# A change to a kernel

A Trainium2 kernel in raw Bass. Each change is traced through the code before it is run; then its result is given, and at the end why.

## The inputs

From the reference program:

~~~python
D_MODEL = 1024
BATCH = 1
SEQ = 512
DEPTH = 2
DEC_BATCH = 8
DEC_SEQ = 8
PAST_LEN = 4096
PAGE_SIZE = 128
EXPAND = 2
D_MIX = EXPAND * D_MODEL
D_SSD = D_MIX // 2
D_RET = D_MIX // 4
D_POOL = D_MIX // 4
SSD_HEAD_DIM = 64
SSD_HEADS = D_SSD // SSD_HEAD_DIM
SSD_GROUPS = 2
SSD_HPG = SSD_HEADS // SSD_GROUPS
SSD_STATE = 128
CONV_WIDTH = 4
CONV_DIM = D_SSD + 2 * SSD_GROUPS * SSD_STATE
SSD_CHUNK = 128
RET_HEADS = 8
RET_HEAD_DIM = D_RET // RET_HEADS
RET_CHUNK = 128
ROPE_BASE = 10000.0
POOL_WINDOWS = (2, 4, 8, 16)
POOL_GROUPS = len(POOL_WINDOWS)
POOL_GROUP_DIM = D_POOL // POOL_GROUPS
POOL_BUF = max(POOL_WINDOWS) - 1
EPS = 1e-6
IN_SIZES = (D_SSD, CONV_DIM, SSD_HEADS, D_RET, D_RET, D_RET, D_RET, D_POOL, D_POOL)
D_IN_PROJ = sum(IN_SIZES)
kernel_name = "hymba_style_ssd_retention_pool_decoder_step"
_drawn_inputs = setup_inputs
def setup_inputs(seed: int = 0) -> dict:
    key = jax.random.key(seed)
    ks = jax.random.split(key, 20)
    f32 = jnp.float32
    nrm = lambda k, s: jax.random.normal(k, s, f32)
    x_prompt = nrm(ks[0], (BATCH, SEQ, D_MODEL))
    x_sample = nrm(ks[1], (DEC_BATCH, DEC_SEQ, D_MODEL))
    state_ssm = 0.1 * nrm(ks[2], (DEPTH, DEC_BATCH, SSD_HEADS, SSD_HEAD_DIM, SSD_STATE))
    state_conv = nrm(ks[3], (DEPTH, DEC_BATCH, CONV_WIDTH - 1, CONV_DIM))
    state_ret = 0.1 * nrm(ks[4], (DEPTH, DEC_BATCH, RET_HEADS, RET_HEAD_DIM, RET_HEAD_DIM))
    state_pool = nrm(ks[5], (DEPTH, DEC_BATCH, POOL_BUF, D_POOL))
    norm_w = 1.0 + 0.02 * nrm(ks[6], (DEPTH, D_MODEL))
    w_in = nrm(ks[7], (DEPTH, D_MODEL, D_IN_PROJ)) * D_MODEL ** -0.5
    conv_w = nrm(ks[8], (DEPTH, CONV_WIDTH, CONV_DIM)) * CONV_WIDTH ** -0.5
    conv_b = 0.02 * nrm(ks[9], (DEPTH, CONV_DIM))
    dt0 = jnp.exp(jax.random.uniform(ks[10], (DEPTH, SSD_HEADS), f32, math.log(1e-3), math.log(1e-1)))
    dt_bias = dt0 + jnp.log(-jnp.expm1(-dt0))
    a_log = jnp.log(jax.random.uniform(ks[11], (DEPTH, SSD_HEADS), f32, 1.0, 16.0))
    d_skip = 1.0 + 0.1 * nrm(ks[12], (DEPTH, SSD_HEADS))
    ssd_norm_w = 1.0 + 0.02 * nrm(ks[13], (DEPTH, D_SSD))
    ret_norm_w = 1.0 + 0.02 * nrm(ks[14], (DEPTH, D_RET))
    pool_w = nrm(ks[15], (DEPTH, POOL_GROUPS, POOL_GROUP_DIM, POOL_GROUP_DIM)) * POOL_GROUP_DIM ** -0.5
    pool_scale = 1.0 + 0.1 * nrm(ks[16], (DEPTH, D_POOL))
    w_out = nrm(ks[17], (DEPTH, D_MIX, D_MODEL)) * D_MIX ** -0.5
    final_norm_w = 1.0 + 0.02 * nrm(ks[18], (D_MODEL,))
    return {"x_prompt": x_prompt, "x_sample": x_sample,
            "state_ssm": state_ssm, "state_conv": state_conv, "state_ret": state_ret, "state_pool": state_pool,
            "norm_w": norm_w, "w_in": w_in, "conv_w": conv_w, "conv_b": conv_b,
            "dt_bias": dt_bias, "a_log": a_log, "d_skip": d_skip,
            "ssd_norm_w": ssd_norm_w, "ret_norm_w": ret_norm_w,
            "pool_w": pool_w, "pool_scale": pool_scale, "w_out": w_out, "final_norm_w": final_norm_w}
def setup_inputs(seed=0):
    import zlib
    import numpy as np
    out = dict(_drawn_inputs(seed))
    spreads = {}
    factors = {'ssd_norm_w': 3.532, 'ret_norm_w': 22.563, 'final_norm_w': 8.461, 'pool_scale': 5.128}
    for name, (base, spread) in spreads.items():
        noise = np.random.default_rng([zlib.crc32(name.encode()), seed]).standard_normal(out[name].shape)
        drawn = base * np.exp(spread * noise) if base else spread * noise
        out[name] = __import__('jax').numpy.asarray(drawn.astype(out[name].dtype))
    for name, factor in factors.items():
        out[name] = (out[name] * factor).astype(out[name].dtype)
    return out
~~~

## The kernel

This version passes the check below. Parts that the changes do not touch are left out, as marked.

~~~python
from contextlib import ExitStack
import numpy as np
import concourse.bass as bass
from concourse import mybir
F32 = mybir.dt.float32
F32R = mybir.dt.float32r
ALU = mybir.AluOpType
ACT = mybir.ActivationFunctionType
P = 128
DEPTH = 2
D_MODEL = 1024
SEQ = 512
NB, NT = 8, 8
SMP = NB * NT
TOK = SEQ + SMP
HALF = TOK // 2
KT = D_MODEL // P
HEADS = 16
# ... lines 19 to 36 left out
U_GRET = U_POOL + 4
U_GPOOL = U_GRET + RP
U_Z = U_GPOOL + 4
# ... lines 40 to 48 stand in the diff
Y_AT = {0: (0, 1, 2), 1: (3, 4, 5), 2: (6, 7)}
RAW = 2
STRIPS = 4
# ... lines 52 to 69 left out
PHALO = PB + SEQ + NB * (PB + NT)
# ... lines 71 to 76 left out
def table_places():
    at, n = {}, 0
    for name, w in (("ident", P), ("blk", P), ("causal", P), ("smask", SMP), ("bmask", 2), ("bpair", NB // 2),
                    ("cos", TOK), ("sin", TOK), ("dmask", RH * CH),
                    ("inner", RP * CH), ("edec", RH), ("sedec", RH),
                    ("cdec", RP), ("scdec", RP), ("cnt", 4 * 16), ("fnw", KT)):
        at[name] = (n, w)
# ... lines 84 to 88 left out
        self.eng, self.chain, self.of, self.n, self.last = eng, chain, of, 0, None
    def go(self, ins, signal=None, n=None, layer=None):
        if signal is None:
            self.n += 1
            signal, n = self.chain, self.n
        else:
            signal, n = self.of(signal, n, layer)
        ins.then_inc(signal, 1)
        self.last = (signal, n)
    def settle(self):
        if self.last is not None:
            self.eng.wait_ge(*self.last)
            self.last = None
# ... lines 102 to 105 left out
def trunk(nc: bass.Bass, a):
    with ExitStack() as ctx:
        top = [(nc.sbuf_base + 63) // 64 * 64]
        def place(name, shape, dt=F32, at=None):
            size = 4
            for d in shape[1:]:
                size *= d
            off = top[0] if at is None else at
            t = nc.alloc_sbuf_tensor_at(name, shape, dt, offset=off)
            if at is None:
                top[0] = off + (size + 31) // 32 * 32
                assert top[0] <= nc.sbuf_usable_end, (name, top[0] - nc.sbuf_usable_end)
            return t
        each = {}
        def sem(name, per_layer=0):
            s = ctx.enter_context(nc.semaphore(name))
            each[s.num] = per_layer
            return s
        def counted(now):
            def of(signal, n, layer=None):
                return signal, n + each[signal.num] * (now() if layer is None else layer)
            return of
        hin = place("hin", [P, 2, KT, TOK], F32R)
        w_raw = place("w_raw", [P, RAW, KT, P])
# ... lines 130 to 132 left out
        mix = place("mix", [P, 2, 2, 4, TOK], F32R)
# ... lines 134 to 147 left out
        xbc_two = place("xbc", [P, CONV_CHUNKS, TOK + SMP])
        xbc = xbc_two[:, :, 0:TOK]
        qk_at = top[0]
        qk = place("qk", [P, 2 * RP, TOK])
        x = place("x", [P, KT, TOK], at=qk_at)
        vT = place("vT", [P, RP, TOK])
# ... lines 154 to 156 left out
        cvt = place("conv_out", [P, 2, PHALO])
        tmp = place("tmp", [P, 2, TOK])
        two_at = top[0]
        ssq = place("ssq", [P, TOK])
        rstd = place("rstd", [P, TOK])
# ... lines 162 to 167 left out
        cso = place("conv_state_out", [P, CONV_CHUNKS, 1 + NB, 3])
        pst = place("pool_state", [P, 4, NB, PB])
        pso = place("pool_state_out", [P, 4, 1 + NB, PB])
# ... lines 171 to 179 stand in the diff
        bseq_ = place("b_tok_seq", [P, 2, GROUPS * P])
        el = place("exp_last", [P, HEADS])
        els = place("exp_last_sample", [P, HEADS, NB])
        dt_raw, dt_e, dt_u, dt_l, dt_r, dt_s, dt_v, dt_w, reset = (xbc[0:HEADS, i, :] for i in range(9))
        cum = stk[0:HEADS, 0:TOK]
        ret_sq = (tmp[:, 0, :], tmp[:, 1, :], xbc[:, 8, :], xbc[:, 9, :])
        rstds = (rstd[:, :], ssq[:, :])
        sq_hi = [place(f"branch_square_high_{g}", [P, TOK], F32R, at=xbc_at + 4 * (TOK + SMP) * (8 + g))[:, :]
                 for g in range(GROUPS)]
        sq_lo = [place(f"branch_square_low_{g}", [P, TOK], F32R, at=(halo_at, cvt_at)[g])[:, :] for g in range(GROUPS)]
        z_gate = [halo[:, 0, 0:TOK], halo[:, 1, 0:TOK], cvt[:, 0, 0:TOK], cvt[:, 1, 0:TOK]]
# ... lines 191 to 198 left out
        kwm = [place("k_to_end_seq_0", [P, RP * P], at=masked)[0:SMP, :],
               place("k_to_end_seq_1", [P, RP * P], at=rw + 4 * 3072)[0:SMP, :],
               stk[0:SMP, 0:RP * P], ssq[0:SMP, 0:RP * P]]
        ones_ = place("ones", [P, P])
        ones = ones_[:, :]
        acc = ctx.enter_context(nc.psum_tensor("acc", [P, 2, 2, 512], F32))
        mb = ctx.enter_context(nc.psum_tensor("misc", [P, 4, 512], F32))
# ... lines 206 to 209 left out
        def acc_of(unit):
            return acc[:, unit % 2, :, 0:HALF]
        def halves(ap):
            return ap.rearrange("p (a n) -> p a n", a=2)
        def cols(t):
            return slice(t * CH, t * CH + (CH if t < TILES - 1 else SMP))
        def rows(t):
            return CH if t < TILES - 1 else SMP
        def cols_twice(t):
            return slice(t * CH, (t + 1) * CH)
        def strip(i):
            return slice(32 * i, 32 * (i + 1))
        tab_in = sem("tables_loaded")
# ... lines 223 to 230 stand in the diff
        s_raw = [sem(f"w_loaded_{i}") for i in range(RAW)]
        s_par = sem("params_loaded", 48)
        s_st = sem("small_states_loaded", 32)
        w0_in = sem("first_w_part_loaded")
        w0_hi = sem("first_w_part_high")
        w0_lo = sem("first_w_part_split")
        w_hid = sem("w_high", UNITS)
        w_split = sem("w_split", UNITS)
        proj = sem("projected", UNITS)
# ... lines 240 to 246 stand in the diff
        p_lo = sem("raw_h_split", KT)
        h_full = sem("h_scaled", KT)
        h_hi = sem("h_high", KT)
# ... lines 250 to 345 left out
        def _(sp):
            l = 0
            of = counted(lambda: l)
            def load(unit):
                sp.dma_start(w_raw[:, unit % RAW, :, :], a["w"][unit]).then_inc(s_raw[unit % RAW], 16)
# ... lines 351 to 364 left out
            def beside(l, s):
# ... lines 366 to 374 left out
                if s == 8:
# ... lines 376 to 378 left out
                    sp.dma_start(a["cum"][HEADS * SEQ:].rearrange("(h n) -> h n", h=HEADS),
                                 cum[:, SEQ:TOK]).then_inc(cum_out, 16)
# ... lines 381 to 387 left out
                if s == S_RST - 1:
                    sp.wait_ge(*of(r_s, TILES - 1))
                    for e in range(2):
                        r = slice(e * HD, (e + 1) * HD)
# ... lines 392 to 429 left out
                        sp.dma_start(x[:, 2 * i:2 * i + 2, :], a["x" if l == 0 else "x_kept"][:, 2 * i:2 * i + 2, :])\
                          .then_inc(x_back[i], 16)
# ... lines 432 to 444 stand in the diff
            for l in range(DEPTH):
                if l:
# ... lines 447 to 451 left out
                for u in range(UNITS):
# ... lines 453 to 460 left out
                    if l + 1 < DEPTH and u == U_OUT + 10:
                        sp.wait_ge(*of(y_full, KT))
                        sp.dma_start(vec[:, :], a["vec"][l + 1]).then_inc(vec_in, 16)
                        sp.dma_start(wdt_all[:, :], a["wdt"][l + 1]).then_inc(dt_in, 16)
# ... lines 465 to 468 left out
            for half in range(2):
                c = slice(half * HALF, (half + 1) * HALF)
# ... lines 471 to 475 left out
        def _(pe):
# ... lines 477 to 484 left out
            def products(u, half, k):
                unit = whole(l, u)
                out = acc_of(unit)[:, half, :]
                hi, lo = operands(u, k, slice(half * HALF, (half + 1) * HALF))
# ... lines 489 to 492 left out
            def dt_parts(first, end):
                for half in range(2):
                    for k in range(first, end):
                        if half == 0 and l:
                            pe.wait_ge(*of(x_new, OUT_CHUNKS + k + 1, l - 1))
                        elif half == 0 and k % 2 == 0:
                            pe.wait_ge(*of(s_x[k // 2], 16))
                        r = strip(k % 4)
                        mm = pe.matmul(mb[r, half, 0:HALF], wdt[:, k, :], halves(x[:, k, :])[:, half, :],
# ... lines 502 to 513 stand in the diff
                for step in range(KT + LAG):
                    if step == LAG:
                        dt_parts(2, 4)
# ... lines 517 to 519 left out
                    for u, k in ((1, step - LAG), (0, step)):
# ... lines 521 to 526 left out
                        elif k == (0 if u else KT // 2):
# ... lines 528 to 545 left out
            def project(u, between=None, at=KT - 1, then=None, then_at=KT):
                pe.wait_ge(*of(w_split, u + 1))
                o = u - U_OUT
                if u == 1:
                    pe.wait_ge(*of(x_new, 2 * OUT_CHUNKS, l - 1))
                elif o < 2:
                    pe.wait_ge(*of(evac, u - 1))
                else:
                    pe.wait_ge(*of(x_new, o - 1))
                for half in range(2):
                    for k in range(KT):
                        if half == 0 and u == EARLY:
                            pe.wait_ge(*of(h_lo, k + 1))
                        if half == 0 and o == 0:
                            pe.wait_ge(*of(mix_lo, k + 1))
                        if half == 0 and o == OUT_CHUNKS:
                            pe.wait_ge(*of(y_lo, k + 1))
                        mm = products(u, half, k)
                        if half * KT + k == at and between is not None:
                            between()
                        if half * KT + k == then_at and then is not None:
                            then()
# ... lines 568 to 573 stand in the diff
                pe.wait_ge(*of(sqd, KT, at))
                for half in range(2):
                    mm = pe.matmul(mb[:, 2 + half, 0:HALF], ones, halves(last)[:, half, :], start=False, stop=True)
                mm.then_inc(nsum, 1)
# ... lines 578 to 593 left out
            def ssd_y(t):
# ... lines 595 to 605 left out
                for j in range(PAIRS):
# ... lines 607 to 610 left out
                    for e in range(2):
                        h = 2 * j + e
                        r = slice(e * HD, (e + 1) * HD)
# ... lines 614 to 727 left out
            def ssd_norm_sum(g):
                pe.wait_ge(*of(b_lo, g + 1))
                pe.wait_ge(*of(b_ln, RP))
                for half in range(2):
                    out = mb[:, 2 * g + half, 0:HALF]
                    pe.matmul(out, ones_r[:, :], halves(sq_hi[g])[:, half, :], start=True, stop=False)
                    mm = pe.matmul(out, ones_r[:, :], halves(sq_lo[g])[:, half, :], start=False, stop=True)
                mm.then_inc(b_sum, 1)
            def pool_mm_(g):
# ... lines 737 to 739 left out
                for half in range(2):
                    mm = pe.matmul(dst[:, half, :], pw[:, g, :], halves(vT[:, g, :])[:, half, :],
                                   start=True, stop=True)
                mm.then_inc(pool_mm, 1)
            def project_last():
# ... lines 745 to 750 left out
                def sum_of(half):
                    out = mb[:, 2 + half, 0:HALF]
                    pe.wait_ge(add_half, half + 1)
                    pe.matmul(out, ones, halves(ssq[:, :])[:, half, :], start=True, stop=False)
                    pe.wait_ge(sq_half, 2 * half + 2)
                    pe.matmul(out, ones, halves(tmp[:, (KT - 1) % 2, :])[:, half, :], start=False,
# ... lines 757 to 768 left out
            for i in range(WARM):
                pe.matmul(mb[:, i % 2, 0:P], ones, ones, start=True, stop=True)
            for l in range(DEPTH):
# ... lines 772 to 775 left out
                for u in range(1, UNITS if l + 1 < DEPTH else UNITS - 2):
                    if U_GPOOL + 2 <= u < U_GPOOL + 6:
                        pe.wait_ge(*of(pool_out, u - U_GPOOL - 1))
                    if u == S_RST:
                        project(u, lambda: ret_inter(0), 2, lambda: ret_inter(1), KT + 1)
                    elif S_RST < u <= S_RST + 2:
                        project(u, lambda: ret_sums(u - S_RST - 1))
                    elif u == S_SST:
# ... lines 784 to 786 left out
                        project(u, beside)
                    elif u == S_SST + 1:
                        project(u, lambda: ssd_inter(1))
                        ssd_inter_turn()
                    elif u == S_SST + 2:
                        project(u, lambda: ssd_sums(0, 0))
                    elif u == S_SST + 3:
                        project(u, lambda: ssd_sums(0, 1), 2)
                        ssd_sums(1, 0)
# ... lines 796 to 810 stand in the diff
                        pe.wait_ge(*of(tab_in, 16))
                        pe.wait_ge(*of(stk_ok, 1))
                        for t in range(TILES):
# ... lines 814 to 827 left out
        def _(eng):
# ... lines 829 to 832 left out
            def high(unit):
# ... lines 834 to 836 left out
                go(act(w_hi[:, unit % 2, :, :], w_raw[:, unit % RAW, :, :], ACT.Copy), w_hid, unit + 1, 0)
            def raw_high(j, at):
                go(act(raw_h(0, j), x[:, j, :], ACT.Copy, scale=vec[:, V_NW + j:V_NW + j + 1]), p_hi, j + 1, at)
            def split_y(j):
                eng.wait_ge(*of(y_full, j + 1))
                go(act(hin[:, 0, j, :], xbc[:, j, :], ACT.Copy), y_hi, j + 1)
            def half_high(u):
                for j in (2 * u, 2 * u + 1):
                    eng.wait_ge(*of(h_full, j + 1))
                    go(act(hin[:, 0, j, :], x[:, j, :], ACT.Copy), h_hi, j + 1)
            def square(j, at):
                go(act(tmp[:, j % 2, :], x[:, j, :], ACT.Square), sqd, j + 1, at)
            def rs(src, n):
                go(act(halves(rstd[:, :]), src, ACT.Ln, scale=1.0 / n, bias=eps[:, 0:1]))
                settle()
                return act(rstd[:, :], rstd[:, :], ACT.Exp, scale=-0.5)
            def norm_rstd(at):
                eng.wait_ge(*of(nsum, 1, at))
                go(rs(mb[:, 2:4, 0:HALF], D_MODEL), n_rstd, 1, at)
            def read_out(u):
                src = acc_of(whole(l, u))
                if u < U_CONV:
# ... lines 859 to 862 left out
                    go(act(halves(qk[:, i, :]), src, ACT.Copy, scale=1.0 if i < RP else HD ** -0.5), evac, u + 1)
                elif u < U_GRET:
# ... lines 865 to 868 left out
                    go(act(hb[:, w:w + HALF], src[:, 0, :], ACT.Copy))
                    go(act(hb[:, w + HALF:w + SEQ], src[:, 1, 0:SEQ - HALF], ACT.Copy))
                    go(act(hb[:, w + SEQ:].rearrange("p (b n) -> p b n", b=NB)[:, :, w:],
                           src[:, 1, SEQ - HALF:].rearrange("p (b n) -> p b n", b=NB), ACT.Copy), evac, u + 1)
                elif u < U_GPOOL:
                    go(act(halves(qk[:, RP + u - U_GRET, :]), src, ACT.Silu), evac, u + 1)
                elif u < U_Z:
# ... lines 876 to 878 left out
                    go(act(halves(tmp[:, i % 2, :]), src, ACT.Silu), evac, u + 1)
                else:
# ... lines 881 to 885 left out
                    go(act(halves(z_gate[i % 4]), src, ACT.Silu), evac, u + 1)
# ... lines 887 to 917 left out
            def two_rstd(i, n):
                for q in range(2):
# ... lines 920 to 922 left out
                    go(act(halves(rstds[q]), mb[:, 2 * q:2 * q + 2, 0:HALF], ACT.Ln, scale=1.0 / n, bias=eps[:, 0:1]),
# ... lines 924 to 927 left out
            def ret_slot(t):
                n = rows(t)
                eng.wait_ge(*of(rT, t + 1))
# ... lines 931 to 936 stand in the diff
            for j in range(KT):
# ... lines 938 to 944 stand in the diff
                    high(1)
                if j % 2 == 0:
                    eng.wait_ge(*of(s_x[j // 2], 16))
                raw_high(j, 0)
            for j in range(KT):
                if j >= 2:
                    eng.wait_ge(*of(sq_add, j - 1))
                square(j, 0)
            for l in range(DEPTH):
                for u in range(UNITS if l + 1 < DEPTH else UNITS - 2):
                    if u == S_SST + 1:
                        eng.wait_ge(*of(hs_I, 2))
                        go(act(itok[:, :], mb[:, 2:4, :].rearrange("p a n -> p (a n)"), ACT.Copy), hs_E, 1)
# ... lines 958 to 961 left out
                    if m >= 0:
# ... lines 963 to 967 left out
                        if m >= 2:
                            eng.wait_ge(*of(sq_add, m - 1, l + 1))
                        square(m, l + 1)
                        if l + 1 == DEPTH:
                            settle()
                            go(act(x[:, m, :], x[:, m, :], ACT.Copy, scale=T("fnw")[:, m:m + 1]))
                    if u == 0 and l:
                        norm_rstd(l)
                    if whole(l, u) + 2 < DEPTH * UNITS and not ahead:
# ... lines 977 to 985 stand in the diff
                        t = (u - S_SSD) // 2
                        if t > 0:
# ... lines 988 to 990 left out
                        go(act(btok[:, :, :], mb[:, 3, 0:256].rearrange("p (g n) -> p g n", g=2), ACT.Copy),
# ... lines 992 to 998 left out
                    if u == DT_AT:
                        eng.wait_ge(*of(s_par, 48))
                        eng.wait_ge(*of(dt_ok, 1))
                        go(act(dt_raw, dt_raw, ACT.Identity, bias=hvec[:, 0:1]))
                        settle()
                        go(act(dt_e, dt_raw, ACT.Abs))
# ... lines 1005 to 1015 stand in the diff
                        i = u - U_CONV - 1
                        k = CONV_ORDER[i]
                        eng.wait_ge(*of(halo_used, i + 1))
                        cb = vec[:, V_CB + k:V_CB + k + 1]
                        go(act(xbc[:, k, 0:SEQ], cvt[:, i % 2, 0:SEQ], ACT.Silu, bias=cb))
                        sampled = cvt[:, i % 2, 3 + SEQ:HALO].rearrange("p (b n) -> p b n", b=NB)[:, :, 0:NT]
# ... lines 1022 to 1043 left out
                    if u == S_RL:
                        for i in range(RP):
                            eng.wait_ge(*of(ret_full, i + 1))
                            go(act(mix[:, 1, 0, i, :], qk[:, i, :], ACT.Copy), mix_hi, i + 1)
                    if S_NORM <= u < S_NORM + GROUPS:
                        g = u - S_NORM
                        for j in range(4 * g, 4 * g + 4):
# ... lines 1051 to 1055 left out
                            go(act(tmp[:, j % 2, :], xbc[:, j, :], ACT.Square), b_sq, RP + j + 1)
                        eng.wait_ge(*of(b_add, 4 * g + 4))
                        go(act(sq_hi[g], z_gate[g], ACT.Copy), b_hi, g + 1)
# ... lines 1059 to 1063 left out
            def square_half(m, half):
                eng.wait_ge(x_half, 2 * half + m - (KT - 2) + 1)
                go(act(halves(tmp[:, m % 2, :])[:, half, :], halves(x[:, m, :])[:, half, :], ACT.Square),
                   sq_half, 2 * half + m - (KT - 2) + 1)
                settle()
                go(act(halves(x[:, m, :])[:, half, :], halves(x[:, m, :])[:, half, :], ACT.Copy,
                       scale=T("fnw")[:, m:m + 1]), x_weighted, 2 * half + m - (KT - 2) + 1)
            def rstd_of(half):
                r = halves(rstd[:, :])[:, half, :]
                eng.wait_ge(sum_half, half + 1)
                go(act(r, mb[:, 2 + half, 0:HALF], ACT.Ln, scale=1.0 / D_MODEL, bias=eps[:, 0:1]))
# ... lines 1075 to 1077 left out
            eng.wait_ge(*of(sq_add, KT - 2, DEPTH))
# ... lines 1079 to 1085 left out
        def _(eng):
# ... lines 1087 to 1090 left out
            def split(unit):
                eng.wait_ge(*of(w_hid, unit + 1, 0))
                go(V.tensor_tensor(w_lo[:, unit % 2, :, :], w_raw[:, unit % RAW, :, :],
                                   w_hi[:, unit % 2, :, :].bitcast(F32), ALU.subtract), w_split, unit + 1, 0)
            def raw_low(j, at):
                eng.wait_ge(*of(p_hi, j + 1, at))
                go(V.scalar_tensor_tensor(out=raw_h(1, j), in0=x[:, j, :], scalar=v_(V_NW + j),
                                          in1=raw_h(0, j).bitcast(F32), op0=ALU.mult, op1=ALU.subtract), p_lo, j + 1, at)
            def add_square(j, at):
                eng.wait_ge(*of(sqd, j + 1, at))
                settle()
                if j == 0:
                    go(V.tensor_copy(ssq[:, :], tmp[:, j % 2, :]), sq_add, j + 1, at)
                else:
                    go(V.tensor_tensor(ssq[:, :], ssq[:, :], tmp[:, j % 2, :], ALU.add), sq_add, j + 1, at)
            def read_early(u):
                eng.wait_ge(*of(proj, u + 1))
                eng.wait_ge(*of(n_rstd, 1))
                settle()
                src = acc_of(whole(l, u))
# ... lines 1111 to 1121 stand in the diff
                go(V.tensor_tensor(wdt[:, :, :], wdt[:, :, :], v_(V_NW, KT).unsqueeze(2).to_broadcast([P, KT, DT_W]),
                                   ALU.mult), dt_w_ok, 1, at)
            def scaled(first, end):
                eng.wait_ge(*of(dt_sum, 1))
                for j in range(first, end + 1):
                    if j < end:
                        if l and j % 2 == 0:
                            eng.wait_ge(*of(x_out[j // 2], 16, l - 1))
                        go(V.scalar_tensor_tensor(out=x[:, j, :], in0=x[:, j, :], scalar=v_(V_NW + j),
                                                  in1=rstd[:, :], op0=ALU.mult, op1=ALU.mult), h_full, j + 1)
                    if j > first:
# ... lines 1133 to 1137 left out
            def dt_part(k):
                if k == 0:
                    eng.wait_ge(*of(dt_s1, 1))
                    go(V.tensor_scalar(dt_u, dt_e, 1.0, None, ALU.add), dt_s2, 1)
# ... lines 1142 to 1144 left out
                elif k == 2:
# ... lines 1146 to 1149 left out
                    go(V.scalar_tensor_tensor(out=dt_r, in0=dt_raw, scalar=0.0, in1=dt_r, op0=ALU.max, op1=ALU.add))
                elif k == 3:
                    go(V.tensor_scalar(dt_v, dt_r, na[:, 0:1], -1.0, ALU.mult, ALU.mult))
                    go(V.tensor_copy(stk[32:32 + HEADS, 0:TOK], dt_r))
                    settle()
                    go(V.tensor_tensor_scan(cum, reset, dt_v, 0.0, ALU.mult, ALU.add))
                elif k == 4:
# ... lines 1157 to 1165 left out
                elif k == 6:
                    eng.wait_ge(*of(wl_ok, 1))
                    go(V.tensor_tensor(stk[64:64 + HEADS, 0:TOK], dt_w, dt_r, ALU.mult))
                    settle()
                    go(V.tensor_copy(gm[0:96, 0, :].rearrange("p (a n) -> p a n", a=2), stk[:, SEQ:].unsqueeze(1).to_broadcast([96, 2, SMP])), stk_ok, 1)
            def conv(i):
# ... lines 1172 to 1176 left out
                h, o = halo[:, i % 2, :], cvt[:, i % 2, 0:CVO]
# ... lines 1178 to 1285 left out
            def ssd_decayed(first, end):
                eng.wait_ge(*of(hs_I, first // STRIPS + 1))
# ... lines 1288 to 1391 left out
            def ret_add(q):
# ... lines 1393 to 1395 left out
                go(V.tensor_tensor(st, st, mb[:, :, 0:RP * HD], ALU.add), rs_n, q + 1)
            def pool(i):
# ... lines 1398 to 1400 left out
                bufs = (cvt[:, 0, :], cvt[:, 1, :])
                while w < WINDOWS[i]:
                    dst = bufs[0]
                    settle()
                    go(V.tensor_tensor(dst[:, 2 * w - 1:PHALO], cur[:, 2 * w - 1:PHALO], cur[:, w - 1:PHALO - w],
                                       ALU.add))
                    cur, w, bufs = dst, 2 * w, bufs[::-1]
                settle()
                go(V.tensor_tensor(cur[:, PB:PB + 16], cur[:, PB:PB + 16], T("cnt")[:, i * 16:(i + 1) * 16], ALU.mult))
                settle()
                raw = halo[:, i % 2, :]
                go(V.scalar_tensor_tensor(out=vT[:, i, 0:SEQ], in0=cur[:, PB:PB + SEQ], scalar=1.0 / WINDOWS[i],
                                          in1=raw[:, PB:PB + SEQ], op0=ALU.mult, op1=ALU.subtract))
# ... lines 1414 to 1416 left out
                go(V.scalar_tensor_tensor(out=vT[:, i, SEQ:].rearrange("p (b k) -> p b k", b=NB), in0=seqs(cur),
                                          scalar=1.0 / WINDOWS[i], in1=seqs(raw), op0=ALU.mult, op1=ALU.subtract),
# ... lines 1419 to 1421 left out
            def pool_gate(i):
                eng.wait_ge(*of(pool_mm, i + 1))
                settle()
                go(V.scalar_tensor_tensor(out=halves(vT[:, i, :]), in0=acc_of(whole(l, U_GPOOL + i)), scalar=v_(V_PS + i),
                                          in1=halves(tmp[:, i % 2, :]), op0=ALU.mult, op1=ALU.mult),
                   pool_out, i + 1)
            def ret_out(i):
# ... lines 1429 to 1431 left out
                go(V.scalar_tensor_tensor(out=q, in0=q, scalar=v_(V_RN + i), in1=rstds[i % 2], op0=ALU.mult,
                                          op1=ALU.mult), b_used, i + 1)
                settle()
                go(V.tensor_tensor(q, q, qk[:, RP + i, :], ALU.mult), ret_full, i + 1)
# ... lines 1436 to 1438 left out
            def z_use(i):
                eng.wait_ge(*of(evac, U_Z + i + 1))
                settle()
                go(V.tensor_tensor(xbc[:, i, :], xbc[:, i, :], z_gate[i % 4], ALU.mult), g_z_used, i + 1)
            go(V.memset(pad[:, :], 0.0))
            go(V.memset(stk[:, :], 0.0))
            go(V.memset(ones, 1.0))
# ... lines 1446 to 1448 left out
            for j in range(KT):
                if j == 1:
# ... lines 1451 to 1457 stand in the diff
                if j == 4:
                    split(1)
# ... lines 1460 to 1462 left out
            for l in range(DEPTH):
                for u in range(UNITS if l + 1 < DEPTH else UNITS - 2):
# ... lines 1465 to 1472 left out
                    if o >= 0:
# ... lines 1474 to 1478 left out
                        go(V.tensor_tensor(halves(x[:, m, :]), halves(x[:, m, :]), acc_of(whole(l, u)), ALU.add),
                           x_new, o + 1)
# ... lines 1481 to 1487 stand in the diff
                    if u == UNITS - 4 and l + 1 < DEPTH:
                        dt_weights(l + 1)
# ... lines 1490 to 1493 left out
                            scaled(2 * u, 2 * u + 2)
                    if l == 0 and u == U_Q:
# ... lines 1496 to 1502 stand in the diff
                        dt_part(u - DT_AT)
                    if u == S_STK:
# ... lines 1505 to 1547 left out
                    if S_NORM <= u < S_NORM + GROUPS:
                        g = u - S_NORM
                        for j in range(4 * g, 4 * g + 4):
                            eng.wait_ge(*of(b_sq, RP + j + 1))
                            settle()
                            if j % 4 == 0:
                                go(V.tensor_copy(z_gate[g], tmp[:, j % 2, :]), b_add, j + 1)
                            else:
                                go(V.tensor_tensor(z_gate[g], z_gate[g], tmp[:, j % 2, :], ALU.add), b_add, j + 1)
                        if g == 0:
                            go(V.tensor_copy(ones_r[:, :], ones))
# ... lines 1559 to 1659 left out
def tables():
    f = np.float32
    t = np.zeros((P, TAB_N), f)
    def put(name, v):
        o, w = TAB[name]
        v = np.asarray(v, f).reshape(v.shape[0], w)
        t[:v.shape[0], o:o + w] = v
    i = np.arange(P)
# ... lines 1668 to 1670 left out
    s = np.arange(SMP)
# ... lines 1672 to 1675 left out
    put("bpair", (s[:, None] // NT % 4 == np.arange(NB // 2)[None, :]) * 1.0)
    put("bmask", ((i % SMP)[:, None] // NT == strip_seq) * 1.0)
    pos = np.concatenate([np.arange(SEQ), PAST + s % NT]).astype(f)
    half = HD // 2
    inv = (10000.0 ** (-np.arange(half) / half)).astype(f)
    o = np.tile(rot_order(), 2)
    ang = (pos[None, :] * inv[o % half][:, None]).astype(f)
    put("cos", np.cos(ang.astype(np.float64)))
    put("sin", np.sin(ang.astype(np.float64)) * np.where(o < half, -1.0, 1.0)[:, None])
    lg = np.log1p(-np.exp2(-5.0 - np.arange(RH, dtype=f))).astype(f)
    pair = np.arange(RH).reshape(RP, 2).T.reshape(-1)
    def decay(n, mask, rel):
        d = np.exp((np.maximum(rel, 0).astype(f)[:, None, :] * lg[pair][None, :, None]).astype(f))
        return np.where(mask[:, None, :], d, 0.0)
    put("dmask", decay(P, i[None, :] >= i[:, None], i[None, :] - i[:, None]))
    head = 2 * np.arange(RP)[None, :] + i[:, None] // HD
    put("inner", np.exp(((i + 1).astype(f)[None, None, :] * lg[head][:, :, None]).astype(f)))
    put("edec", np.exp(((CH - 1 - i).astype(f)[:, None] * lg[None, :]).astype(f)))
    put("sedec", np.exp(((NT - 1 - s % NT).astype(f)[:, None] * lg[None, :]).astype(f)))
    put("cdec", np.exp((f(CH) * lg[head]).astype(f)))
    put("scdec", np.exp((f(NT) * lg[head]).astype(f)))
    k = np.arange(16)
    put("cnt", np.tile(np.concatenate([w / np.minimum(k + 1.0, w) for w in WINDOWS])[None, :], (P, 1)))
    return t
def resets():
    col = np.arange(TOK)
    start = np.where(col < SEQ, col % CH == 0, (col - SEQ) % NT == 0)
    return np.tile(np.where(start, 0.0, 1.0)[None, :], (HEADS, 1)).astype(np.float32)
_OUTS = {
    "y": (P, KT, TOK), "ssm_p": (DEPTH, P, HEADS * HD), "ssm_s": (DEPTH, NB, P, HEADS * HD),
# ... lines 1706 to 1708 left out
def lay_out(v):
    v = {k: np.asarray(q) for k, q in v.items()}
    rot = (np.arange(RH)[:, None] * HD + rot_order()[None, :]).reshape(-1)
    w_in, w_out = v["w_in"], v["w_out"]
    z, c, dt, q, k, vv, gr, u, gp, end = np.cumsum([0, 1024, 1536, HEADS, 512, 512, 512, 512, 512, 512])
# ... lines 1714 to 1721 stand in the diff
    w = w.reshape(DEPTH, KT, P, U_OUT, P).transpose(0, 3, 2, 1, 4)
    wo = w_out.reshape(DEPTH, 2, KT, P, OUT_CHUNKS, P)
    wo = np.stack([wo[:, 0], np.roll(wo[:, 1], RP, axis=1)], axis=1)
    wo = [wo[:, 1 - o // OUT_CHUNKS, :, :, o % OUT_CHUNKS].transpose(0, 2, 1, 3) for o in range(2 * OUT_CHUNKS)]
    w = np.concatenate([w, np.stack(wo, axis=1)], axis=1).reshape(DEPTH * UNITS, P, KT, P)
    w = np.concatenate([w, np.zeros((2, P, KT, P), w.dtype)])
    def on_parts(a):
        return a.reshape(DEPTH, -1, P).transpose(0, 2, 1)
    cw = v["conv_w"].reshape(DEPTH, CW, CONV_CHUNKS, P).transpose(0, 3, 2, 1).reshape(DEPTH, P, -1)
    vec = np.concatenate([on_parts(v["norm_w"]), cw, on_parts(v["conv_b"]),
                          on_parts(np.repeat(v["d_skip"], HD, axis=1)), on_parts(v["ssd_norm_w"]),
                          on_parts(v["ret_norm_w"]), on_parts(v["pool_scale"])], axis=2)
    vec = np.concatenate([vec, np.zeros((1, P, V_N), vec.dtype)])
    x = np.concatenate([v["x_prompt"].reshape(SEQ, D_MODEL), v["x_sample"].reshape(SMP, D_MODEL)])
    tab = tables()
    o, n = TAB["fnw"]
    tab[:, o:o + n] = v["final_norm_w"].reshape(KT, P).T
    ret = v["state_ret"][:, :, :, rot_order(), :].reshape(DEPTH, NB, RP, 2, HD, HD)
    return {
        "x": x.T.reshape(KT, P, TOK).transpose(1, 0, 2), "tab": tab, "reset": resets(), "w": w, "wdt": wdt, "vec": vec,
        "hvec": np.stack([v["dt_bias"], v["a_log"]], axis=2), "pw": v["pool_w"].transpose(0, 2, 1, 3),
        "cst": v["state_conv"].reshape(DEPTH, NB, 3, CONV_CHUNKS, P).transpose(0, 4, 3, 1, 2),
        "pst": v["state_pool"].reshape(DEPTH, NB, PB, 4, P).transpose(0, 4, 3, 1, 2),
        "ssm0": v["state_ssm"].reshape(DEPTH, NB, HEADS * HD, P).transpose(0, 1, 3, 2),
        "ret0": ret[:, RET_SEQ_OF].transpose(0, 3, 4, 1, 2, 5).reshape(DEPTH, P, NB, RP, HD),
    }
def taken(r):
    y = r["y"].transpose(1, 0, 2).reshape(D_MODEL, TOK).T
    back = np.argsort(rot_order())
    def ssm(a, n):
        return a.reshape(DEPTH, n, P, HEADS * HD).transpose(0, 1, 3, 2).reshape(DEPTH, n, HEADS, HD, P)
    def ret(a, n):
        a = a.reshape(DEPTH, n, 2, HD, RP, HD).transpose(0, 1, 4, 2, 3, 5).reshape(DEPTH, n, RH, HD, HD)
        return a[:, :, :, back, :]
    def small(a, w):
        return a.transpose(0, 3, 4, 2, 1).reshape(DEPTH, 1 + NB, w, -1)
    conv, pool = small(r["conv_o"], 3), small(r["pool_o"], PB)
    c = np.ascontiguousarray
    return (c(y[:SEQ]).reshape(1, SEQ, D_MODEL), c(y[SEQ:]).reshape(NB, NT, D_MODEL),
# ... lines 1761 to 1763 left out
def program(bacc, arrays):
# ... lines 1765 to 1768 left out
    a["cum"] = nc.dram_tensor("cum_rows", (HEADS * TOK,), F32, kind="Internal").ap()
    a["x_kept"] = nc.dram_tensor("x_kept", (P, KT, TOK), F32, kind="Internal").ap()
# ... lines 1771 to 1779 left out
~~~

## The check

Each version is built for the chip and then run in the instruction-level simulator with its race detector on. The run must end, and the outputs must be finite and agree with the reference within bounds. A version can fail by a data race, a semaphore race, a deadlock, NaN or inf, wrong values, a read of memory that it has not written, or a refusal by the build. The simulator fills memory that was never written with NaN and refuses most reads of bytes that still belong to an earlier tile.

## Change 1, to the kernel above

~~~diff
--- before.py
+++ after.py
@@ -40,9 +40,9 @@
 U_OUT = U_Z + PAIRS
 LAG = 4
 EARLY = 5
-DT_AT = 3
+DT_AT = 4
 DT_W = 32
-WARM = 16
+WARM = 11
 OUT_CHUNKS = D_MODEL // P
 UNITS = U_OUT + 2 * OUT_CHUNKS
 CONV_ORDER = (8, 9, 10, 11, 0, 1, 2, 3, 4, 5, 6, 7)
@@ -171,9 +171,8 @@
         stk = place("stacked", [96, TOK])
         tokv_at = top[0]
         tokv = place("token_vecs", [P, TILES, 96])
-        wdt_all = place("w_dt", [P, KT * DT_W + HEADS], at=tokv_at)
+        wdt_all = place("w_dt", [P, KT * DT_W], at=tokv_at)
         wdt = wdt_all[:, 0:KT * DT_W].rearrange("p (k n) -> p k n", k=KT)
-        fold = wdt_all[:, KT * DT_W:]
         gm = place("scores", [P, GROUPS, CH])
         btok = place("b_tok", [P, GROUPS, P])
         masked = top[0]
@@ -223,8 +222,6 @@
         dt_in = sem("w_dt_loaded", 16)
         dt_w_ok = sem("w_dt_weighted", 1)
         dt_sum = sem("dt_parts_summed", 1)
-        dt_part_ok = sem("dt_parts_read", 1)
-        dt_fold = sem("dt_folded", 1)
         dt_ok = sem("dt_scaled", 1)
         vec_in = sem("layer_vectors_loaded", 16)
         s_x = [sem(f"x_loaded_{i}") for i in range(4)]
@@ -240,7 +237,7 @@
         evac = sem("acc_read", U_OUT)
         x_new = sem("x_updated", 2 * OUT_CHUNKS)
         sqd = sem("squared", KT)
-        sq_add = sem("squares_added", KT - 1)
+        sq_add = sem("squares_added", KT)
         nsum = sem("norm_sum", 1)
         n_rstd = sem("norm_rstd", 1)
         p_hi = sem("raw_h_high", KT)
@@ -432,13 +429,12 @@
             def keep(i):
                 sp.wait_ge(*of(x_new, OUT_CHUNKS + 2 * i + 2, 0))
                 sp.dma_start(a["x_kept"][:, 2 * i:2 * i + 2, :], x[:, 2 * i:2 * i + 2, :]).then_inc(x_out[i], 16)
+            first, rest = slice(0, KT // 2), slice(KT // 2, KT)
             sp.dma_start(vec[:, :], a["vec"][0]).then_inc(vec_in, 16)
+            sp.dma_start(w_raw[:, 0, first, :], a["w"][0][:, first, :]).then_inc(w0_in, 16)
             sp.dma_start(wdt_all[:, :], a["wdt"][0]).then_inc(dt_in, 16)
-            first, rest = slice(0, KT // 2), slice(KT // 2, KT)
-            for i in range(4):
+            for i in range(1, 4):
                 sp.dma_start(x[:, 2 * i:2 * i + 2, :], a["x"][:, 2 * i:2 * i + 2, :]).then_inc(s_x[i], 16)
-                if i == 0:
-                    sp.dma_start(w_raw[:, 0, first, :], a["w"][0][:, first, :]).then_inc(w0_in, 16)
                 if i == 1:
                     sp.dma_start(w_raw[:, 0, rest, :], a["w"][0][:, rest, :]).then_inc(s_raw[0], 16)
                     load(1)
@@ -502,12 +498,6 @@
                                        start=k < 4, stop=k >= 4)
                 if end == KT:
                     mm.then_inc(dt_sum, 1)
-            def dt_folded():
-                pe.wait_ge(*of(dt_part_ok, 1))
-                for half in range(2):
-                    mm = pe.matmul(mb[0:HEADS, half, 0:HALF], fold, halves(cvt[:, 0, 0:TOK])[:, half, :],
-                                   start=True, stop=True)
-                mm.then_inc(dt_fold, 1)
             def project_first():
                 pe.wait_ge(*of(dt_w_ok, 1))
                 dt_parts(0, 2)
@@ -568,6 +558,13 @@
                 mm.then_inc(proj, 1)
             def norm_sum(at):
                 last = tmp[:, (KT - 1) % 2, :]
+                if at:
+                    pe.wait_ge(*of(sq_add, KT, at))
+                    for half in range(2):
+                        mm = pe.matmul(mb[:, 2 + half, 0:HALF], ones, halves(ssq[:, :])[:, half, :],
+                                       start=True, stop=True)
+                    mm.then_inc(nsum, 1)
+                    return
                 pe.wait_ge(*of(sq_add, KT - 1, at))
                 for half in range(2):
                     pe.matmul(mb[:, 2 + half, 0:HALF], ones, halves(ssq[:, :])[:, half, :], start=True, stop=False)
@@ -796,15 +793,13 @@
                     elif u == S_SST + 4:
                         project(u, lambda: ssd_sums(1, 1), KT)
                     elif u == S_NORM + 3:
-                        project(u, lambda: (ssd_norm_sum(0), ssd_norm_sum(1)), 2)
+                        project(u, lambda: (ssd_norm_sum(0), ssd_norm_sum(1)), 4)
                     elif u == S_RN + 2:
                         project(u, lambda: (ret_norm_sum(2), ret_norm_sum(3)), KT + KT // 2)
                     elif U_GPOOL < u < U_GPOOL + 4 and (u - S_SSD) % 2 == 0:
                         project(u, lambda: pool_mm_(u - U_GPOOL - 1))
                     elif u > 1 or l:
                         project(u)
-                    if u == 2:
-                        dt_folded()
                     if U_GPOOL < u < U_GPOOL + 4 and (u - S_SSD) % 2 == 1:
                         pool_mm_(u - U_GPOOL - 1)
                     if u == S_STK:
@@ -931,6 +926,7 @@
                 if t > 0:
                     eng.wait_ge(*of(r_S, t))
                 go(act(vtok[0:n, :], mb[0:n, 3, :], ACT.Copy), r_v, t + 1)
+            eng.dma_start(x[:, 0:2, :], a["x"][:, 0:2, :]).then_inc(s_x[0], 16)
             eng.preload_act_table_set("natural_log_exp_and_others")
             eng.wait_ge(*of(eps_ok, 1))
             eng.wait_ge(*of(vec_in, 16))
@@ -938,7 +934,7 @@
                 if j == 1:
                     eng.wait_ge(w0_in, 16)
                     go(act(w_hi[:, 0, 0:KT // 2, :], w_raw[:, 0, 0:KT // 2, :], ACT.Copy), w0_hi, 1)
-                if j == 2:
+                if j == 4:
                     eng.wait_ge(*of(s_raw[0], 16))
                     go(act(w_hi[:, 0, KT // 2:KT, :], w_raw[:, 0, KT // 2:KT, :], ACT.Copy), w_hid, 1, 0)
                 if j == 4:
@@ -977,9 +973,6 @@
                         high(whole(l, u) + 2)
                     if u == 0 and l == 0:
                         norm_rstd(l)
-                    if u == 0:
-                        eng.wait_ge(*of(dt_sum, 1))
-                        go(act(halves(cvt[:, 0, 0:TOK]), mb[:, 0:2, 0:HALF], ACT.Copy), dt_part_ok, 1)
                     eng.wait_ge(*of(proj, u + 1))
                     even = S_SSD <= u < S_SST and (u - S_SSD) % 2 == 0
                     if even:
@@ -1005,11 +998,11 @@
                         settle()
                         go(act(dt_e, dt_e, ACT.Exp, scale=-1.0), dt_s1, 1)
                         go(act(na[:, :], hvec[:, 1:2], ACT.Exp))
-                    if u == 5:
+                    if u == 6:
                         eng.wait_ge(*of(dt_s2, 1))
                         settle()
                         go(act(dt_l, dt_u, ACT.Ln), dt_s3, 1)
-                    if u == 8:
+                    if u == 9:
                         eng.wait_ge(*of(cum_ok, 1))
                         go(act(dt_w, dt_s, ACT.Exp), wl_ok, 1)
                     if U_CONV < u <= U_POOL:
@@ -1111,11 +1104,14 @@
                 dst = vT[:, u - U_V, :] if u < U_Q else qk[:, u - U_Q, :]
                 go(V.tensor_tensor(halves(dst), src, halves(rstd[:, :]), ALU.mult), evac, u + 1)
             def dt_scaled():
-                eng.wait_ge(*of(dt_fold, 1))
-                eng.wait_ge(*of(n_rstd, 1))
-                settle()
-                go(V.tensor_tensor(halves(dt_raw), mb[0:HEADS, 0:2, 0:HALF], halves(rstd[0:HEADS, :]), ALU.mult),
-                   dt_ok, 1)
+                eng.wait_ge(*of(dt_sum, 1))
+                settle()
+                go(V.tensor_copy(halves(dt_raw), mb[0:HEADS, 0:2, 0:HALF]))
+                for j in range(1, 4):
+                    settle()
+                    go(V.tensor_tensor(halves(dt_raw), halves(dt_raw), mb[32 * j:32 * j + HEADS, 0:2, 0:HALF], ALU.add))
+                settle()
+                go(V.tensor_tensor(dt_raw, dt_raw, rstd[0:HEADS, :], ALU.mult), dt_ok, 1)
             def dt_weights(at):
                 eng.wait_ge(*of(dt_in, 16, at))
                 eng.wait_ge(*of(vec_in, 16, at))
@@ -1451,7 +1447,7 @@
                     eng.wait_ge(w0_hi, 1)
                     go(V.tensor_tensor(w_lo[:, 0, 0:KT // 2, :], w_raw[:, 0, 0:KT // 2, :],
                                        w_hi[:, 0, 0:KT // 2, :].bitcast(F32), ALU.subtract), w0_lo, 1)
-                if j == 2:
+                if j == 4:
                     eng.wait_ge(*of(w_hid, 1, 0))
                     go(V.tensor_tensor(w_lo[:, 0, KT // 2:KT, :], w_raw[:, 0, KT // 2:KT, :],
                                        w_hi[:, 0, KT // 2:KT, :].bitcast(F32), ALU.subtract), w_split, 1, 0)
@@ -1481,7 +1477,7 @@
                         if o >= OUT_CHUNKS:
                             if l + 1 < DEPTH:
                                 raw_low(m, l + 1)
-                            if m < KT - 1:
+                            if m < KT - 1 or l + 1 < DEPTH:
                                 add_square(m, l + 1)
                             if not ahead and whole(l, u) + 2 < DEPTH * UNITS:
                                 split(whole(l, u) + 2)
@@ -1496,7 +1492,7 @@
                         eng.wait_ge(*of(tab_in, 16))
                     if U_Q <= u < U_CONV:
                         rotate(u - U_Q)
-                    if u == 2:
+                    if u == 4:
                         dt_scaled()
                     if DT_AT <= u < DT_AT + 8:
                         settle()
@@ -1714,8 +1710,7 @@
     cc = w_in[:, :, c:dt].reshape(DEPTH, D_MODEL, CONV_CHUNKS, P)[:, :, list(CONV_ORDER)]
     wdt = np.zeros((DEPTH, P, KT, DT_W), w_in.dtype)
     wdt[..., 0:HEADS] = w_in[:, :, dt:q].reshape(DEPTH, KT, P, HEADS).transpose(0, 2, 1, 3)
-    fold = np.tile((np.arange(P)[:, None] % DT_W == np.arange(HEADS)[None, :]) * 1.0, (DEPTH, 1, 1)).astype(w_in.dtype)
-    wdt = np.concatenate([wdt.reshape(DEPTH, P, -1), fold], axis=2)
+    wdt = wdt.reshape(DEPTH, P, -1)
     w = np.concatenate([w_in[:, :, vv:gr], w_in[:, :, q:k][:, :, rot], w_in[:, :, k:vv][:, :, rot],
                         cc.reshape(DEPTH, D_MODEL, -1), w_in[:, :, u:gp], w_in[:, :, gr:u], w_in[:, :, gp:end],
                         w_in[:, :, z:c]], axis=2)
~~~

### Trace

**Step 1. The diff, in order.**
- `DT_AT` 3 to 4, `WARM` 16 to 11.
- `wdt_all` loses its 16 `fold` columns. It lies at `tokv_at`.
- Semaphores `dt_part_ok` and `dt_fold` are removed.
- `sq_add` goes from a per-layer stride of 7 (`KT - 1`) to 8 (`KT`).
- Start-up loads are reordered. `x[:, 0:2]` moves to the ACT queue, still on `s_x[0]`.
- `dt_folded` is removed from PE.
- `norm_sum(at)` for `at > 0` waits `sq_add` at `KT` and sums `ssq` alone into misc banks 2 and 3.
- `ssd_norm_sum` is called after `products` step 4 instead of 2 (`half * KT + k == at`).
- The upper half of unit 0's weight split moves from `j == 2` to `j == 4` on ACT and DVE.
- The ACT copy of misc banks 0 and 1 into `cvt` goes. The ACT steps of dt move one unit later.
- `dt_scaled` adds four strips of misc banks 0 and 1, and runs at `u == 4`.
- The DVE adds square 7 too when `l + 1 < DEPTH`.
- The host drops `fold`.

**Step 2. `fold` and `wdt_all`.** The tile is now `[P, 256]` and the host array reshapes to 8 * 32 = 256 columns, so the load matches. `tokv` needs 5 * 96 = 480 words over the same bytes, so the smaller tile stays within them. The remaining printed code names neither `fold` nor the two removed semaphores.

**Step 3. Start-up loads.** Could `s_x[0]` be counted twice? The SP loop is now `range(1, 4)`, so only the ACT transfer adds 16, and `wait_ge(*of(s_x[j // 2], 16))` sees exactly one full increment. `w0_in` is issued once. At `j == 4` ACT makes `w_hid` 1 and then runs `high(1)`; the DVE waits `w_hid` 1 and then runs `split(1)`. Inside the start-up loop, ACT's `raw_high` calls for j = 0 to 3 wait only on loads, so no cycle shows there.

**Step 4. `dt_scaled`.** The dt matmuls write `mb[r, half, 0:HALF]` in four 32-partition strips, and `dt_sum` rises after the last. The new code waits for it. Each add takes one SBUF input and one PSUM input at partition 32j. The Trainium skill limits VectorE to one PSUM tensor input, and its quadrant hang needs two SBUF inputs; neither bites. The `settle()` calls order the chain through `dt_raw`.

The direct `n_rstd` wait is gone. Is `rstd` ready? `read_early` waits `n_rstd` on the same engine; its call lines are left out, although `scaled` also reads `rstd` with no `n_rstd` wait of its own. No fault is shown.

**Step 5. The one-unit shift.** DVE parts 0, 2, 4 and 6 now fall at u = 4, 6, 8 and 10. ACT's steps fall at 4, 6 and 9. At u = 4 the DVE gives `dt_ok` before part 0 waits `dt_s1`, and ACT waits `dt_ok` before giving `dt_s1`. Part 7 ends at u = 11, before ACT writes `xbc` at u = 13. SP's transfer of `cum` at `s == 8` was not moved, and its wait is left out.

**Step 6. How `sq_add` counts.** `of` returns `n + each[signal.num] * layer`, while `go` always does `ins.then_inc(signal, 1)`. A stride must therefore equal the true number of increments at each earlier stage. Stage 0 is the start-up, stage 1 follows layer 0, stage 2 follows layer 1.

How many does stage 0 give? Its loop lies in left-out lines that no hunk alters, so the question is what the printed code permits. `norm_sum(0)` still waits `sq_add` at 7, multiplies `ssq`, and then adds `last = tmp[:, 1, :]`, which is square 7, after `sqd` 8. That is right only if `ssq` holds squares 0 to 6. An eighth add would count square 7 twice or race with the read. The former stride of 7 says the same: with eight increments in stage 0, the former stage 1 wait at 7 + 7 = 14 would have passed after only six stage 1 adds. Stage 0 thus gives 7, and still does.

**Step 7. Stage 1 by hand.** The count starts at 7. In layer 0, `m < KT - 1 or l + 1 < DEPTH` holds for every m, so eight adds follow.
- m = 0 brings the count to 8, while its recorded value is 1 + 8 = 9.
- m = 1 brings 9. ACT's m = 2 wait, `of(sq_add, 1, 1)`, is 9, so it needs the add of m = 1 where the add of m = 0 was meant.
- m = 4 brings 12, recorded as 13.
- m = 6 brings 14. ACT's m = 7 wait is 6 + 8 = 14.
- m = 7 brings 15, recorded as 16.

PE in `norm_sum(1)` waits `of(sq_add, KT, 1)` = 8 + 8 = 16. The count stands at 15.

**Step 8. Can a later increment supply the sixteenth?** The next `add_square` has `at = 2`, in layer 1's output units. Those need `proj` from PE in layer 1. ACT enters layer 1 through `norm_rstd(1)`, which waits `nsum`, and `nsum` comes only after the blocked wait. PE is in order, so it cannot run ahead to the `proj` that the stage 2 squares need. The wait is never met.

There is an earlier hazard of the same kind. If a DVE `settle()` follows `add_square` with no `go` between, it waits for 9 on a count of 8 that only the DVE itself raises. A `split` usually stands between; the value of `ahead` is left out. Either way the result is a stop.

**Step 9. Remaining places.** `ssd_norm_sum` keeps its waits on `b_lo` and `b_ln`; moving it two `products` steps alters no operand. In the new `norm_sum` branch each half starts and stops in its own bank, which is legal. Fewer warm-up matmuls change no value.

**Step 10. Weighing.** Layer 0's altered paths show no certain fault. The stride of 8 against seven start-up increments makes every stage 1 wait one too high, and PE's wait for 16 against 15 is certain on every schedule. Increments come from the DVE alone and the waits are too strict rather than too weak, so a race is less likely to be reported first. The forecast is a hang at the turn from layer 0 to layer 1.

Verdict before the run: it deadlocks (chance of passing: 4 in 100).

### Result

The version deadlocked.

~~~text
DeadlockException: Deadlock detected!
simulate(): machine quiescent with 44 timeline(s) still parked — deadlock:
  core 0 I-10438: parked on SemWait { wait: SyncWait { sync_type: semaphore, id: 117, ant_name: Some("w_high"), wait_mode: sem_ge_imm, wait_value: Some(63), wait_reg: None }, receive_overhead_ns: 7 }
  core 0 I-11579: parked on SemWait { wait: SyncWait { sync_type: semaphore, id: 119, ant_name: Some("projected"), wait_mode: sem_ge_imm, wait_value: Some(65), wait_reg: None }, receive_overhead_ns: 35 }
  core 0 I-331: parked on SemWait { wait: SyncWait { sync_type: semaphore, id: 118, ant_name: Some("w_split"), wait_mode: sem_ge_imm, wait_value: Some(63), wait_reg: None }, receive_overhead_ns: 0 }
  core 0 I-4322: parked on SemWait { wait: SyncWait { sync_type: semaphore, id: 123, ant_name: Some("squares_added"), wait_mode: sem_ge_imm, wait_value: Some(16), wait_reg: None }, receive_overhead_ns: 29 }
[cut]
~~~

## Trying a fix

Steps 6 to 8 found this fault. The message's `squares_added` wait for 16 is the stage 1 wait in `norm_sum`, 8 + 8 against 7 + 8 increments. Its `w_high`, `w_split` and `projected` waits likely follow from it; the rest is cut. The bases must be 0, 7 and 15.

~~~diff
--- before.py
+++ after.py
@@ -118,11 +118,14 @@
             return t
         each = {}
-        def sem(name, per_layer=0):
+        short = {}
+        def sem(name, per_layer=0, first_short=0):
             s = ctx.enter_context(nc.semaphore(name))
             each[s.num] = per_layer
+            short[s.num] = first_short
             return s
         def counted(now):
             def of(signal, n, layer=None):
-                return signal, n + each[signal.num] * (now() if layer is None else layer)
+                at = now() if layer is None else layer
+                return signal, n + each[signal.num] * at - (short[signal.num] if at else 0)
             return of
         hin = place("hin", [P, 2, KT, TOK], F32R)
@@ -238,5 +241,5 @@
         x_new = sem("x_updated", 2 * OUT_CHUNKS)
         sqd = sem("squared", KT)
-        sq_add = sem("squares_added", KT)
+        sq_add = sem("squares_added", KT, 1)
         nsum = sem("norm_sum", 1)
         n_rstd = sem("norm_rstd", 1)
~~~

Stage 0 still ends at 7. Stage 1 now runs from 8 to 15, so `norm_sum(1)` waits for 15, and the final stage starts after 15; the ACT wait for its sixth add becomes 21. Recorded DVE values use the same rule, so `settle()` agrees. Every other semaphore has a shortage of zero. The remaining risk is a second fault in layer 1, hidden by the stop, or a left-out `sq_add` use that bypasses `of`. Both seem less likely than a pass. Chance of passing: 85 in 100.

The patched version passed the check.

The run confirms that the declared bases now agree with the increments; the patched version was not run on a chip. The patch cures the fault and gives up no part of the change. "The bases must be 0, 7 and 15" holds only while all eight adds stay on `squares_added`. Another place is the start-up norm, with an eighth add there and PE summing `ssq` alone. The run tests no hunk of the change alone.

## Why change 1 failed

The deciding rule comes from the code. `go` always adds one with `ins.then_inc(signal, 1)`, while `of` sets each stage's base from the declared stride, so that base must equal the increments the earlier stages really make. Before the change, seven adds at start-up and seven at the layer turn matched the stride `KT - 1`, with square 7 summed by PE.

A chip would be harmed too: the count cannot reach the awaited value there either, and the Trainium skill's page on debugging hangs names unsatisfiable semaphore waits as a cause.

The trace in hindsight. The forecast was right, and steps 6 to 8 decided it.

Step 6 inferred the seven start-up adds, since that DVE loop is left out; the unmet wait fits it, and so does the pass of the patched version, whose second base is 7. Steps 4 and 5 left open who waits for `n_rstd` ahead of `dt_scaled` and what orders the `cum` transfer. The patched version leaves those parts of the change as they are and passes, though no run tests them alone. Step 8's doubt about a `settle()` on 9 with a count of 8 likely did not come first, since the parked wait on `w_high` at 63 fits DVE being past the adds.

To carry over. When a change alters how often a counted semaphore rises in any stage, or alters its per-layer stride, count the increments of every stage, start-up included, and compare the running total with each later wait value.
